# A change to a kernel

A Trainium2 kernel in Tile. Each change is traced through the code before it is run; then its result is given, and at the end why.

## The inputs

From the reference program:

~~~python
D_MODEL = 1024
BATCH = 1
SEQ = 1024
DEPTH = 1
DEC_BATCH = 1
DEC_SEQ = 32
PAST_LEN = 1024
CHUNK = 64
D_ATT = D_MODEL // 2
D_SSM = D_MODEL // 2
D_MIX = D_ATT + D_SSM
N_HEADS = D_ATT // 64
HEAD_DIM = 64
SSM_GROUP = 16
N_SSM_GROUPS = D_SSM // SSM_GROUP
STATE_DIM = 64
Q_BLOCK = 128
EPS = 1e-6
D_IN = 4 * D_ATT + 2 * D_SSM
kernel_name = 'hymba_s5_stickbreaking_stream_step'
~~~

The reference program's inputs, by name, type and shape:

~~~text
x_prompt: float32 [1, 1024, 1024]
x_sample: float32 [1, 32, 1024]
cache_k: float32 [1, 1, 1024, 8, 64]
cache_v: float32 [1, 1, 1024, 8, 64]
state_ssm_re: float32 [1, 1, 32, 64]
state_ssm_im: float32 [1, 1, 32, 64]
ln_g: float32 [1, 1024]
w_in: float32 [1, 1024, 3072]
ssm_a_re: float32 [1, 32, 64]
ssm_a_im: float32 [1, 32, 64]
ssm_log_dt: float32 [1, 32]
ssm_b_re: float32 [1, 32, 64, 16]
ssm_b_im: float32 [1, 32, 64, 16]
ssm_c_re: float32 [1, 32, 16, 64]
ssm_c_im: float32 [1, 32, 16, 64]
ssm_d: float32 [1, 512]
w_glu: float32 [1, 512, 512]
b_glu: float32 [1, 512]
g_att: float32 [1, 512]
g_ssm: float32 [1, 512]
w_out: float32 [1, 1024, 1024]
final_g: float32 [1024]
~~~

## The kernel

This version passes the check below. Parts that the changes do not touch are left out, as marked.

~~~python
import math
from contextlib import ExitStack
import concourse.bass as bass
import concourse.tile as tile
from concourse import mybir
from concourse._compat import with_exitstack
F32 = mybir.dt.float32
F32R = mybir.dt.float32r
BF = mybir.dt.bfloat16
I32 = mybir.dt.int32
AF = mybir.ActivationFunctionType
OP = mybir.AluOpType
D = 1024
TP = 1024
TS = 32
T = TP + TS
H = 8
KT = D // 128
EPS = 1e-6
TC = [(0, 256), (256, 384), (640, 416)]
NM = 416
NCH = 133
NB = 134
# ... lines 24 to 30 stand in the diff
               y_out, kT_out, vT_out, st_out):
    nc = tc.nc
    const = ctx.enter_context(tc.tile_pool(name="const", bufs=1))
    big = ctx.enter_context(tc.tile_pool(name="big", bufs=1))
    wst = ctx.enter_context(tc.tile_pool(name="wst", bufs=2))
    dram = ctx.enter_context(tc.tile_pool(name="dram", bufs=1, space=bass.MemoryType.DRAM))
    psum = ctx.enter_context(tc.tile_pool(name="psum", bufs=1, space=bass.MemoryType.PSUM))
    ctx.enter_context(tc.manual_schedule())
    def pt(tag, n):
        return psum.tile([128, 512], F32, name=tag, tag=tag, bufs=n)
    def p_pj():
        return pt("pj", 2)
    def p_z():
        return pt("z", 3)
    def p_tr():
        return pt("tr", 2)
    def p_pv():
        return pt("pv", 1)
    def act(out, in_, f=AF.Copy, **kw):
        nc.scalar.activation(out, in_, f, **kw)
    def tt(out, a, b, op, eng=None):
        (eng or nc.vector).tensor_tensor(out, a, b, op)
    def ts(out, a, s1, s2, o1, o2=None, eng=None):
        if o2 is None:
            (eng or nc.vector).tensor_scalar(out, a, s1, None, o1)
        else:
            (eng or nc.vector).tensor_scalar(out, a, s1, s2, o1, o2)
    lng = const.tile([128, KT], F32, name="lng")
    nc.sync.dma_start(lng, ln_g)
    xh = big.tile([128, KT, T], F32R, name="xh")
    xl = big.tile([128, KT, T], F32R, name="xl")
# ... lines 62 to 76 stand in the diff
    ident = const.tile([128, 128], F32, name="ident")
    identb = const.tile([128, 128], BF, name="identb")
    maskb = const.tile([128, 160], BF, name="maskb")
    ones = const.tile([128, 128], F32, name="ones")
    nc.vector.memset(ones, 1.0)
    gatt = const.tile([128, 4], F32, name="gatt")
    gssm = const.tile([128, 4], F32, name="gssm")
    bglu = const.tile([128, 4], F32, name="bglu")
    rsA = const.tile([128, 9], F32, name="rsA")
    rsS = const.tile([128, 9], F32, name="rsS")
    Q = {}
    def open_pair0():
        p0 = ctx.enter_context(tc.tile_pool(name="p0", bufs=1))
        Q["A"] = p0.tile([128, TP], F32R, name="qA")
        Q["K"] = p0.tile([128, TP], F32R, name="kA")
        qB[0] = p0.tile([128, TP], F32R, name="qB0")
        kB[0] = p0.tile([128, TP], F32R, name="kB0")
        kL[0] = p0.tile([128, TP], F32R, name="kL0")
        vS[0] = p0.tile([128, 8, 256], F32R, name="vS0")
        for nm in ("BDh", "BDl"):
            Q[nm] = p0.tile([128, 4, 128], F32R, name=nm)
            nc.gpsimd.memset(Q[nm].bitcast(F32), 0.0)
        Q["KSh"] = p0.tile([128, 4, TS], F32R, name="KSh")
        Q["KSl"] = p0.tile([128, 4, TS], F32R, name="KSl")
        Q["VS"] = p0.tile([TS, 4, 256], F32R, name="VS")
        Q["sqA"] = p0.tile([128, T], F32, name="sqA")
    qB, kB, kL, vS = {}, {}, {}, {}
    kvst = ctx.enter_context(tc.tile_pool(name="kvst", bufs=2))
    ssm_d = [dram.tile([128, T], F32, name=f"ssm_d{m}") for m in range(4)]
    att_d = [dram.tile([128, T], F32, name=f"att_d{m}") for m in range(4)]
    def rsqrt(out, src, inv_n, t1, t2):
        ts(t1, src, inv_n, EPS, OP.mult, OP.add)
# ... lines 109 to 112 left out
        ts(t2, t2, -0.5, 1.5, OP.mult, OP.add)
# ... lines 114 to 116 left out
    xin = tc.tile_pool(name="xin", bufs=1, side="right")
    xp = xin.__enter__()
    xr = {}
    def x_load(i):
        t0, n = TC[i]
        xr[i] = xp.tile([128, KT, n], F32, name=f"xr{i}")
        for k in range(0, KT, 4):
            nc.sync.dma_start(xr[i][:, k:k + 4], xTr[:, k:k + 4, t0:t0 + n])
    def x_split(i):
        t0, n = TC[i]
        for k in range(KT):
            c = xh[:, k, t0:t0 + n]
            act(c, xr[i][:, k, :n], scale=lng[:, k:k + 1])
            nc.vector.scalar_tensor_tensor(xl[:, k, t0:t0 + n], xr[i][:, k, :n], lng[:, k:k + 1], c,
                                           OP.mult, OP.subtract)
    def x_sq(i):
        sq = xr[i]
        act(sq, sq, AF.Square)
        tt(sq[:, 0:4], sq[:, 0:4], sq[:, 4:8], OP.add, nc.gpsimd)
        tt(sq[:, 0:2], sq[:, 0:2], sq[:, 2:4], OP.add)
        tt(sq[:, 0], sq[:, 0], sq[:, 1], OP.add)
    def x_rs(i):
        t0, n = TC[i]
        sq = xr[i]
        ps = p_z()
        nc.tensor.matmul(ps[:, :n], ones, sq[:, 0], start=True, stop=True)
        t1 = kvst.tile([128, NM], F32, name="kv_out")
        t2 = kvst.tile([128, NM], F32, name="kv_out")
        rsqrt(rsx[:, t0:t0 + n], ps[:, :n], 1.0 / D, t1[:, :n], t2[:, :n])
    x_load(0)
    w_load(0)
    x_load(1)
    x_load(2)
    nc.sync.dma_start(ident, consts_in[:, 0:128])
    cst = xp.tile([128, 160], F32, name="cst")
    nc.sync.dma_start(cst, consts_in[:, 128:288])
    nc.sync.dma_start(gatt, g_att)
    nc.sync.dma_start(gssm, g_ssm)
    nc.sync.dma_start(bglu, b_glu)
# ... lines 156 to 161 stand in the diff
            f[0] -= 1
        while later and later[0][0] <= 0:
            later.pop(0)[1]()
    def proj(ci, evac):
        wh, wl = hi_t.pop(ci), lo_t.pop(ci)
        for i, (t0, n) in enumerate(TC):
            ps = p_pj()
            for k in range(KT):
# ... lines 170 to 179 stand in the diff
        yield 0.0
        while later:
            yield 0.0
            run_later()
    def scaled(i, t0, n, ps, st):
        o = st.tile([128, NM], F32, name="kv_out")
        tt(o[:, :n], ps[:, :n], rsx[:, t0:t0 + n], OP.mult)
        return o
    def split_q(p, st):
        def evac(i, t0, n, ps):
            m = min(n, TP - t0)
            c = slice(t0, t0 + m)
            qo = scaled(i, t0, n, ps, st)
            qa, qb = Q["A"], qB[p % 2]
            act(qa[0:64, c], qo[0:64, :m])
            act(qb[64:128, c], qo[64:128, :m])
            tt(qa[64:128, c], qo[0:64, :m], qa[0:64, c], OP.subtract)
            tt(qb[0:64, c], qo[64:128, :m], qb[64:128, c], OP.subtract)
            if m < n:
                for hh in range(2):
                    r = slice(64 * hh, 64 * hh + 64)
                    s = 32 * (2 * (p % 2) + hh)
                    act(Q["BDh"][r, p, s:s + 32], qo[r, m:n])
                    tt(Q["BDl"][r, p, s:s + 32], qo[r, m:n], Q["BDh"][r, p, s:s + 32], OP.subtract)
        return evac
    def split_k(p, st):
        def evac(i, t0, n, ps):
            m = min(n, TP - t0)
            c = slice(t0, t0 + m)
            ko = scaled(i, t0, n, ps, st)
            nc.sync.dma_start(kT_out[p * 128:(p + 1) * 128, t0:t0 + n], ko[:, :n])
            ka, kb, kl = Q["K"], kB[p % 2], kL[p % 2]
            act(ka[0:64, c], ko[0:64, :m])
            act(kb[64:128, c], ko[64:128, :m])
            tt(kl[0:64, c], ko[0:64, :m], ka[0:64, c], OP.subtract)
            tt(kl[64:128, c], ko[64:128, :m], kb[64:128, c], OP.subtract)
            act(ka[64:128, c], ko[0:64, :m])
            act(kb[0:64, c], ko[64:128, :m])
            if m < n:
                act(Q["KSh"][:, p], ko[:, m:n])
                tt(Q["KSl"][:, p], ko[:, m:n], Q["KSh"][:, p], OP.subtract)
        return evac
    def split_v(p, st):
        def evac(i, t0, n, ps):
            vo = scaled(i, t0, n, ps, st)
            nc.sync.dma_start(vT_out[p * 128:(p + 1) * 128, t0:t0 + n], vo[:, :n])
            def fin():
                m = min(n, TP - t0)
                nb = m // 128
                pp = p_tr()
                for b in range(nb):
                    nc.tensor.transpose(pp[:, b * 128:(b + 1) * 128], vo[:, b * 128:(b + 1) * 128], ident)
                if m < n:
                    nc.tensor.transpose(pp[0:TS, nb * 128:(nb + 1) * 128], vo[:, m:n], ident)
                b0 = t0 // 128
# ... lines 235 to 241 stand in the diff
            act(dst[:, :, 192 * hh:192 * hh + 64], src[:, :, 64 * hh:64 * hh + 64])
        for hh in range(2):
            tt(dst[:, :, 64 + 64 * hh:128 + 64 * hh], src[:, :, 64 * hh:64 * hh + 64],
               dst[:, :, 192 * hh:192 * hh + 64], OP.subtract)
    def drain(g):
        for _ in g:
# ... lines 248 to 259 stand in the diff
            nc.vector.tensor_copy(identb, ident)
            nc.vector.tensor_copy(maskb, cst)
            xin.__exit__(None, None, None)
            y1 = s1.enter_context(tc.tile_pool(name="y1", bufs=1, side="right"))
            Y1["y"] = y1.tile([128, 4, T], F32, name="y_nat")
            Y1["sq"] = y1.tile([128, T], F32, name="sqS")
            Y1["g"] = y1.tile([128, 4, T], F32, name="tgs")
        s2 = s1.enter_context(ExitStack())
        ss = s2.enter_context(tc.tile_pool(name="ss", bufs=1))
        pin = ss.tile([128, 3, 16], F32, name="pin")
# ... lines 270 to 274 left out
        dst = ss.tile([128, 32], F32, name="dst")
        nc.sync.dma_start(dst, dsk)
# ... lines 277 to 283 left out
        def exp_(out, x, t1, t2):
            ts(t1, x, 1.4426950408889634, MAGIC, OP.mult, OP.add)
            ts(t1, t1, MAGIC, -126.0, OP.subtract, OP.max)
            ts(t1, t1, 127.0, None, OP.min)
            nc.vector.scalar_tensor_tensor(t2, t1, -0.693359375, x, OP.mult, OP.add)
            nc.vector.scalar_tensor_tensor(t2, t1, 2.12194440e-4, t2, OP.mult, OP.add)
            cs = [1.0 / math.factorial(i) for i in range(8, -1, -1)]
            ts(out, t2, cs[0], cs[1], OP.mult, OP.add)
            for c in cs[2:]:
                tt(out, out, t2, OP.mult)
                ts(out, out, c, None, OP.add)
            ts(t1, t1, 127.0, 8388608.0, OP.add, OP.mult)
# ... lines 296 to 298 left out
        def sincos(s_out, c_out, r, t1):
# ... lines 300 to 302 left out
            ts(t1, t1, math.pi / 2, None, OP.add)
            act(c_out, t1, AF.Sin)
        def cm(ore, oim, ar, ai, br, bi, t, eng=None):
            tt(ore, ar, br, OP.mult, eng)
            tt(t, ai, bi, OP.mult, eng)
            tt(ore, ore, t, OP.subtract, eng)
            tt(oim, ar, bi, OP.mult, eng)
            tt(t, ai, br, OP.mult, eng)
            tt(oim, oim, t, OP.add, eng)
        PW = ss.tile([128, 2, 16, 9], F32, name="PW")
        bb = ss.tile([128, 2, 16, 16], F32, name="bb")
        fin = ss.tile([128, 4, 16], F32, name="fin")
        m8, ph, pl = pv(), pv(), pv()
        def params():
# ... lines 317 to 322 left out
            ts(w1, ang, 1.0 / (2 * math.pi), MAGIC, OP.mult, OP.add)
            ts(w1, w1, MAGIC, None, OP.subtract)
# ... lines 325 to 327 left out
            for c in (c1, c2, c3):
                nc.vector.scalar_tensor_tensor(ang, w1, -c, ang, OP.mult, OP.add)
# ... lines 330 to 346 left out
            ts(w1, phi8, MAGIC, MAGIC, OP.add, OP.subtract)
            tt(phi8, phi8, w1, OP.subtract)
            ts(ph, phi8, MAGIC / 4096, MAGIC / 4096, OP.add, OP.subtract)
            tt(pl, phi8, ph, OP.subtract)
# ... lines 351 to 353 left out
            tt(den, w1, w2, OP.add)
            nc.vector.reciprocal(den, den)
            ts(ar1, PW[:, 0, :, 1], -1.0, None, OP.add)
# ... lines 357 to 359 left out
            tt(w1, w1, w2, OP.add)
# ... lines 361 to 363 left out
            tt(w1, w1, w2, OP.subtract)
# ... lines 365 to 370 left out
        def s_tables(m):
# ... lines 372 to 398 left out
            kb = kidx[:, None, :].to_broadcast([128, 4, NB])
# ... lines 400 to 411 left out
        def s_mats(m):
# ... lines 413 to 416 left out
            for r in range(2):
                pp = p_tr()
# ... lines 419 to 460 left out
        def s_states(m):
# ... lines 462 to 473 left out
            dec = ss.tile([128, 4, NB], F32, name="dec")
# ... lines 475 to 479 left out
            n1 = slice(1, NB)
# ... lines 481 to 501 left out
        def s_out(m):
# ... lines 503 to 525 left out
            nc.gpsimd.tensor_copy(Y1["y"][:, m, 0:TP].rearrange("p (n i) -> p i n", i=8), yj[:, ::-1, 0:128])
            nc.gpsimd.tensor_copy(Y1["y"][:, m, TP:T].rearrange("p (n i) -> p i n", i=8), yj[:, ::-1, 129:133])
        def gs_evac(m):
            def evac(i, t0, n, ps):
                zo = scaled(i, t0, n, ps, kvst)
                tg = Y1["g"][:, m, t0:t0 + n]
                act(tg, zo[:, :n], AF.Sigmoid)
                tt(tg, tg, zo[:, :n], OP.mult)
            return evac
        ev = {}
        def at_step(slot, k, f, *a):
            ev.setdefault((slot, k), []).append((f, a))
        def slot(i, g):
            for k, _ in enumerate(g):
                for f, a in ev.pop((i, k), []):
# ... lines 541 to 557 left out
        for m in range(4):
            slot(m, proj(U0 + m, u_evac(m)))
        slot(4, proj(GS0, gs_evac(0)))
        slot(5, proj(GS0 + 1, gs_evac(1)))
        nc.sync.dma_start(st_out, fin)
        s2.close()
        open_pair0()
        gl = s1.enter_context(tc.tile_pool(name="gl", bufs=1, side="right"))
# ... lines 566 to 568 left out
        def glu_w():
            for k in range(4):
                wgr = gl.tile([128, 512], F32, name="wgr", bufs=2)
                nc.sync.dma_start(wgr, w_glu[:, k])
                act(wgh[:, k], wgr)
                tt(wgl[:, k], wgr, wgh[:, k], OP.subtract)
        def glu_y(i):
# ... lines 576 to 579 left out
            tt(yl[:, :, :n], Y1["y"][:, :, t0:t0 + n], yh[:, :, :n], OP.subtract)
            YH[i] = yh, yl
        def glu(i):
            t0, n = TC[i]
            yh, yl = YH[i]
            for m in range(4):
                ps = p_z()
                for k in range(4):
                    for f, (a, b) in enumerate(((wgh, yh), (wgh, yl), (wgl, yh))):
                        nc.tensor.matmul(ps[:, :n], a[:, k, m * 128:(m + 1) * 128], b[:, k, :n],
                                         start=(k == 0 and f == 0), stop=(k == 3 and f == 2))
                sg = kvst.tile([128, NM], F32, name="kv_out")
                act(sg[:, :n], ps[:, :n], AF.Sigmoid, bias=bglu[:, m:m + 1])
                yv = Y1["y"][:, m, t0:t0 + n]
                tt(yv, yv, sg[:, :n], OP.mult)
                if m == 0:
                    tt(Y1["sq"][:, t0:t0 + n], yv, yv, OP.mult, nc.gpsimd)
                else:
                    tt(sg[:, :n], yv, yv, OP.mult, nc.gpsimd)
                    tt(Y1["sq"][:, t0:t0 + n], Y1["sq"][:, t0:t0 + n], sg[:, :n], OP.add, nc.gpsimd)
# ... lines 600 to 612 left out
        slot(6, proj(GS0 + 2, gs_evac(2)))
        slot(7, proj(GS0 + 3, gs_evac(3)))
        slot(8, proj(Q0, split_q(0, kvst)))
        slot(9, proj(Q0 + 1, split_k(0, kvst)))
        slot(10, proj(Q0 + 2, split_v(0, kvst)))
        def sums(rs, sq):
            pp = p_tr()
# ... lines 620 to 623 left out
            for b in range(9):
                n = min(128, T - 128 * b)
                nc.tensor.matmul(pp[:n, b:b + 1], sq[:, 128 * b:128 * b + n], ones[:, 0:1],
                                 start=True, stop=True)
            nc.vector.tensor_copy(s_[:, 0:8], pp[:, 0:8])
            nc.vector.tensor_copy(s_[0:TS, 8:9], pp[0:TS, 8:9])
            rsqrt(rs, s_, 1.0 / 512, a_, b_)
        sums(rsS, Y1["sq"])
    s3 = ctx.enter_context(ExitStack())
    at = s3.enter_context(tc.tile_pool(name="at", bufs=1))
    qB[1] = at.tile([128, TP], F32R, name="qB1")
    kB[1] = at.tile([128, TP], F32R, name="kB1")
    kL[1] = at.tile([128, TP], F32R, name="kL1")
    vS[1] = at.tile([128, 8, 256], F32R, name="vS1")
    NC_ = 2
# ... lines 639 to 650 stand in the diff
    SC = 1.0 / 8.0
    def z_tile(mms, width, dst, mask):
        ps = p_z()
        for i, (a, b, nn) in enumerate(mms):
            nc.tensor.matmul(ps[:, :nn], a, b, start=(i == 0), stop=(i == len(mms) - 1 and mask is None))
        if mask is not None:
# ... lines 657 to 693 stand in the diff
        pend = None
        nblk = 2 * (j + 1)
        vs = vS[p % 2]
        cnt = [0]
        def pv_mm(blocks, wh, wl):
            for kb, c0 in blocks:
                for w in (wh, wl):
                    nc.tensor.matmul(pvt[:, 0:256], vs[:, kb, 128 * h:128 * h + 128], w[:, c0:c0 + 256],
                                     start=(cnt[0] == 0), stop=(cnt[0] == 2 * nblk - 1))
                    cnt[0] += 1
            return len(blocks) * 2 * 262 / 2.4
        for kp in range(j + 1):
            last = kp == j
            pp = p_tr()
            k0, k1 = 2 * kp, 2 * kp + 1
            if last:
                lay = [(bb_, k1, 128), (ba, k0, 256), (bb_, k0, 384)]
                blocks = [(k1, 0), (k0, 256)]
            else:
                lay = [(ba, k0, 0), (bb_, k0, 128), (ba, k1, 256), (bb_, k1, 384)]
# ... lines 714 to 727 stand in the diff
        main = slice(64 * h, 64 * h + 64)
        oth = slice(64 - 64 * h, 128 - 64 * h)
        tmp = at.tile([128, 256], F32, name="pv_tmp")
        act(tmp[main, :n], pvt[oth, :n])
        tt(dst, pvt[main, :n], tmp[main, :n], OP.add)
    def chain(*gs):
# ... lines 734 to 825 stand in the diff
            tt(s[:, c], a, a, OP.mult, nc.gpsimd)
        else:
            t = kvst.tile([128, NM], F32, name="kv_out")
            n = c.stop - c.start
# ... lines 830 to 840 stand in the diff
            nc.vector.scalar_tensor_tensor(a, a, gatt[:, p:p + 1], sg[:, :m], OP.mult, OP.mult)
            nc.sync.dma_start(att_d[p][:, t0:t0 + m], a)
            if m < n:
                nc.vector.tensor_copy(tgaS[:, p], sg[:, m:n])
        return evac
    def gate_sample(p):
        a = attS[:, p]
# ... lines 848 to 854 stand in the diff
    def need(f):
        yield f
    def weave(main, fill):
        wait = [None, False]
        def step():
            if wait[0] is not None:
                if wait[0] not in flags:
                    return None
                wait[0] = None
            try:
                c = next(fill)
            except StopIteration:
                wait[1] = True
                return None
            if isinstance(c, str):
                wait[0] = c
                return 0.0
            return c
        have = 0.0
        for c in main:
            if isinstance(c, str):
                while c not in flags:
                    assert step() is not None, c
                have = 0.0
                continue
            have = min(have + c * ratio[0], 4000.0)
            while have > 0 and not wait[1]:
                d = step()
                if d is None:
                    break
# ... lines 885 to 910 stand in the diff
    s3.close()
    with ExitStack() as s4:
        ou = s4.enter_context(tc.tile_pool(name="ou", bufs=2))
        gf = ou.tile([128, D], F32, name="gf", bufs=1)
        nc.sync.dma_start(gf, bass.AP(tensor=final_g.tensor, offset=final_g.offset, ap=[[0, 128], [1, D]]))
        def blk(b):
            return min(128, T - 128 * b), slice(128 * b, min(T, 128 * b + 128))
        O, X, S = {}, {}, {}
        def load(b):
            n, tsl = blk(b)
            O[b] = ou.tile([128, 8, 128], F32, name="o", bufs=3)
            for m in range(4):
                nc.sync.dma_start(O[b][:, 4 + m, :n], ssm_d[m][:, tsl])
            for m in range(4):
                nc.sync.dma_start(O[b][:, m, :n], att_d[m][:, tsl])
            X[b] = ou.tile([128, D], F32, name="xx", bufs=3)
            nc.sync.dma_start(X[b][:n], xn[tsl])
        def split(b):
            n, _ = blk(b)
            S[b] = ou.tile([128, 8, 128], F32R, name="oh"), ou.tile([128, 8, 128], F32R, name="ol")
            for h in (1, 0):
                c = slice(4 * h, 4 * h + 4)
                act(S[b][0][:, c, :n], O[b][:, c, :n])
                tt(S[b][1][:, c, :n], O[b][:, c, :n], S[b][0][:, c, :n], OP.subtract)
        load(0)
        load(1)
        split(0)
        for b in range(9):
            n, tsl = blk(b)
            if b + 2 < 9:
                load(b + 2)
            oh, ol = S.pop(b)
            xx = X.pop(b)
            y = ou.tile([128, D], F32, name="y")
            for hf in range(2):
                cs = slice(512 * hf, 512 * hf + 512)
                for br, rs in ((1, rsS), (0, rsA)):
                    ps = p_z() if br else p_pj()
                    for k in range(4):
                        kk = 4 * br + k
                        for f, (a, w) in enumerate(((oh, xh), (ol, xh), (oh, xl))):
                            nc.tensor.matmul(ps[:n], a[:, kk, :n], w[:, kk, cs],
                                             start=(k == 0 and f == 0), stop=(k == 3 and f == 2))
                    nc.vector.scalar_tensor_tensor(y[:n, cs], ps[:n], rs[:n, b:b + 1],
                                                   (xx if br else y)[:n, cs], OP.mult, OP.add)
# ... lines 956 to 958 left out
            sq = ou.tile([128, D], F32, name="sqy")
            nc.scalar.activation(sq[:n], y[:n], AF.Square, accum_out=s2_[:n, 0:1])
            rsqrt(s2_[:n, 1:2], s2_[:n, 0:1], 1.0 / D, s2_[:n, 2:3], s2_[:n, 3:4])
            nc.vector.scalar_tensor_tensor(y[:n], y[:n], s2_[:n, 1:2], gf[:n], OP.mult, OP.mult)
            nc.sync.dma_start(y_out[tsl], y[:n])
def _layout(i):
    import numpy as np
    f = np.float32
    A = {k: np.asarray(v) for k, v in i.items()}
    x = np.concatenate([A["x_prompt"][0], A["x_sample"][0]], 0)
    perm = np.concatenate([m * 128 + np.arange(128).reshape(8, 16).T.reshape(-1) for m in range(4)])
    w = A["w_in"][0]
# ... lines 971 to 976 left out
    w_in = np.stack([a.reshape(8, 128, 128).transpose(1, 0, 2) for a in order])
    w_glu = A["w_glu"][0][perm][:, perm].reshape(4, 128, 512).transpose(1, 0, 2)
    wo = A["w_out"][0]
    w_out = np.concatenate([wo[:512], wo[512:][perm]], 0).reshape(8, 128, 1024).transpose(1, 0, 2)
    col = lambda a: a.reshape(-1, 128).T
    pair = lambda a: a.reshape(16, 2, 64).transpose(1, 2, 0).reshape(128, 16)
    prm = np.stack([pair(A["ssm_a_re"][0]), pair(A["ssm_a_im"][0]),
                    pair(np.repeat(A["ssm_log_dt"][0][:, None], 64, 1))], 1)
    h0 = np.stack([pair(A["state_ssm_re"][0, 0]), pair(A["state_ssm_im"][0, 0])], 1)
    pairc = lambda a: a.reshape(16, 2, 64, 16).transpose(1, 2, 0, 3).reshape(128, 16, 16)
    bmat = np.stack([pairc(A["ssm_b_re"][0]), pairc(A["ssm_b_im"][0])], 1)
    ct = [A[n][0].transpose(0, 2, 1) for n in ("ssm_c_re", "ssm_c_im")]
# ... lines 989 to 993 left out
    dsk[112:128] = A["ssm_d"][0].reshape(32, 16).T
# ... lines 995 to 1000 left out
    return {
        "xT": x.T, "xn": x, "w_in": w_in, "ln_g": col(A["ln_g"][0]),
        "kcT": A["cache_k"][0, 0].reshape(1024, 512).T, "vc": A["cache_v"][0, 0].reshape(1024, 512),
        "w_glu": w_glu, "b_glu": col(A["b_glu"][0][perm]), "w_out": w_out,
        "g_att": col(A["g_att"][0]), "g_ssm": col(A["g_ssm"][0][perm]), "final_g": A["final_g"],
# ... lines 1006 to 1008 left out
_OUTS = [("y_out", (T, D)), ("kT_out", (512, T)), ("vT_out", (512, T)), ("st_out", (128, 4, 16))]
def kernel(**inputs):
    import numpy as np
    import concourse.bacc as bacc
    from concourse.bass_utils import run_bass_kernel_spmd
    nc = bacc.Bacc("TRN2", target_bir_lowering=False, num_devices=1)
    arrays, args = {}, []
    for name, a in _layout(inputs).items():
        a = np.ascontiguousarray(a)
        arrays[f"in_{name}"] = a
        args.append(nc.dram_tensor(f"in_{name}", a.shape, mybir.dt.from_np(a.dtype), kind="ExternalInput").ap())
    for name, shape in _OUTS:
        args.append(nc.dram_tensor(name, shape, F32, kind="ExternalOutput").ap())
# ... lines 1022 to 1024 left out
    y, kT, vT, st = (np.asarray(r[n]) for n, _ in _OUTS)
# ... lines 1026 to 1031 left out
~~~

## The check

Each version is built for the chip and then run in the instruction-level simulator with its race detector on. The run must end, and the outputs must be finite and agree with the reference within bounds. A version can fail by a data race, a semaphore race, a deadlock, NaN or inf, wrong values, a read of memory that it has not written, or a refusal by the build. The simulator fills memory that was never written with NaN and refuses most reads of bytes that still belong to an earlier tile. Tile gives a tile its slot at its first write; tiles of one tag take their slots in the order in which the code first writes them, while other ready work may be reordered; a deadlock over slots is found when the kernel is built.

## Change 1, to the kernel above

~~~diff
--- before.py
+++ after.py
@@ -24,7 +24,8 @@
 MAGIC = 12582912.0
 NEG = -1e30
 CW = 1057
-RATIO = (1.2, 1.5, 1.3, 0.8)
+RATIO = (0.55, 1.1, 1.1, 1.1, 1.1, 1.1, 1.1, 0.7)
+VIRT = 1500.0
 @with_exitstack
 def hymba_step(ctx, tc, xT, xn, w_in, ln_g, kcT, vc, w_glu, b_glu, w_out, g_att, g_ssm, final_g,
                prm, h0, bmat, cvec, cbd, dsk, consts_in,
@@ -62,15 +63,17 @@
     raw_t, hi_t, lo_t = {}, {}, {}
     NWC = 24
     def w_load(ci):
-        r = wst.tile([128, KT, 128], F32, name="w_raw", bufs=1)
-        nc.scalar.dma_start(r, w_in[ci])
+        r = wst.tile([128, KT // 2, 128], F32, name="w_raw", bufs=1)
+        nc.scalar.dma_start(r, w_in[ci // 2][:, KT // 2 * (ci % 2):KT // 2 * (ci % 2 + 1)])
         raw_t[ci] = r
     def w_split(ci, eng=None):
-        h = wst.tile([128, KT, 128], F32R, name="w_hi")
-        l = wst.tile([128, KT, 128], F32R, name="w_lo")
+        if ci % 2 == 0:
+            hi_t[ci // 2] = wst.tile([128, KT, 128], F32R, name="w_hi")
+            lo_t[ci // 2] = wst.tile([128, KT, 128], F32R, name="w_lo")
+        c = slice(KT // 2 * (ci % 2), KT // 2 * (ci % 2 + 1))
+        h, l = hi_t[ci // 2][:, c], lo_t[ci // 2][:, c]
         act(h, raw_t[ci])
         tt(l, raw_t.pop(ci), h, OP.subtract, eng or nc.gpsimd)
-        hi_t[ci], lo_t[ci] = h, l
     U0, GS0, Q0 = 0, 4, 8
     QKV = {0: 8, 1: 11, 2: 15, 3: 19}
     GA = {0: 14, 1: 18, 2: 22, 3: 23}
@@ -156,6 +159,8 @@
     w_split(0, nc.vector)
     w_load(1)
     x_split(0)
+    w_split(1, nc.vector)
+    w_load(2)
     later = []
     def run_later():
         for f in list(later):
@@ -170,10 +175,10 @@
                 for a, b, f in ((wh, xh, 0), (wh, xl, 1), (wl, xh, 2)):
                     nc.tensor.matmul(ps[:, :n], a[:, k], b[:, k, t0:t0 + n],
                                      start=(k == 0 and f == 0), stop=(k == KT - 1 and f == 2))
-                if k == 5 and i == 0 and ci + 1 < NWC:
-                    w_split(ci + 1)
-                if k == 2 and i == 1 and ci + 2 < NWC:
-                    w_load(ci + 2)
+                if i < 2 and k == 4 and ci + 1 < NWC:
+                    w_split(2 * ci + 2 + i)
+                if k == 1 and i and 2 * ci + 2 + i < 2 * NWC:
+                    w_load(2 * ci + 2 + i)
                 yield 3 * (n + 6) / 2.4
                 run_later()
             evac(i, t0, n, ps)
@@ -235,7 +240,7 @@
                 stack_v(vS[p % 2][:, b0:b0 + nb], pp[:, :nb * 128].rearrange("p (b c) -> p b c", b=nb))
                 if m < n:
                     stack_v(Q["VS"][:, p:p + 1], pp[0:TS, nb * 128:(nb + 1) * 128].rearrange("p (b c) -> p b c", b=1))
-            later.append([2, fin])
+            later.append([5, fin])
         return evac
     def stack_v(dst, src):
         for hh in range(2):
@@ -248,12 +253,13 @@
             pass
     def wout_gen():
         for k in range(KT):
-            r = wst.tile([128, D], F32, name="w_raw", bufs=1)
-            nc.scalar.dma_start(r, w_out[:, k])
-            yield 1500.0
-            act(xh[:, k, 0:D], r)
-            tt(xl[:, k, 0:D], r, xh[:, k, 0:D], OP.subtract, nc.gpsimd)
-            yield 1500.0
+            for c in (slice(0, 512), slice(512, 1024)):
+                r = wst.tile([128, 512], F32, name="w_raw", bufs=1)
+                nc.scalar.dma_start(r, w_out[:, k, c])
+                yield 900.0
+                act(xh[:, k, c], r)
+                tt(xl[:, k, c], r, xh[:, k, c], OP.subtract, nc.gpsimd)
+                yield 900.0
     with ExitStack() as s1:
         Y1 = {}
         def open_y1():
@@ -639,12 +645,10 @@
     cbuf = [at.tile([128, CW], F32, name=f"cb{i}") for i in range(NC_)]
     for c in cbuf:
         nc.vector.memset(c[:, CW - 1:CW], 1.0)
-    lastH = at.tile([128, 512], F32R, name="lastH")
-    lastL = at.tile([128, 512], F32R, name="lastL")
-    nc.vector.memset(lastH[:, 0:128].bitcast(F32), 0.0)
-    nc.vector.memset(lastL[:, 0:128].bitcast(F32), 0.0)
     n_c = [0]
     attT = {}
+    flags = set()
+    ratio = [1.0]
     attS = at.tile([128, 4, TS], F32, name="attS")
     tgaS = at.tile([128, 4, TS], F32, name="tgaS")
     tga = {}
@@ -657,37 +661,51 @@
             nc.tensor.matmul(ps[:, width - mask.shape[1]:width], identb, mask, start=False, stop=True)
         act(dst[0], ps[:, :width], AF.Sigmoid, scale=-SC)
         act(dst[1], ps[:, :width], AF.Sigmoid, scale=SC)
-    def s1_tile(p, h, t):
-        n = 128 * (t + 1)
-        nm = 256 * (t // 2 + 1)
-        c = cbuf[n_c[0] % NC_]
+    def beta(n):
+        if n <= 512:
+            return at.tile([128, 512], F32, name="betaS", bufs=2)
+        return at.tile([128, CW - 1], F32, name="betaL", bufs=4)
+    def c_tile():
         n_c[0] += 1
-        be = at.tile([128, CW - 1], F32, name="beta", bufs=4)
+        return cbuf[n_c[0] % NC_]
+    def s1_unit(p, h, j, out):
         q = Q["A"] if h == 0 else qB[p % 2]
         k = Q["K"] if h == 0 else kB[p % 2]
         r = slice(64 * h, 64 * h + 64)
-        o = CW - 1 - n
-        qs = slice(128 * t, 128 * t + 128)
-        for s0 in range(0, nm, 512):
-            e = min(s0 + 512, nm)
-            w = min(e, n) - s0
-            mms = [(q[:, qs], k[:, s0:e], e - s0), (q[r, qs], kL[p % 2][r, s0:e], e - s0)]
-            z_tile(mms, w, (c[:, o + s0:o + s0 + w], be[:, s0:s0 + w]), maskb[:, 0:128] if s0 + w == n else None)
-            yield 2 * (e - s0 + 6) / 2.4 + 55
-        return c, be, n
+        nm = 256 * (j + 1)
+        fin = None
+        for t in (2 * j, 2 * j + 1):
+            n = 128 * (t + 1)
+            c, be = c_tile(), beta(n if t % 2 else n + 128)
+            out.append(be)
+            o = CW - 1 - n
+            qs = slice(128 * t, 128 * t + 128)
+            for s0 in range(0, nm, 512):
+                e = min(s0 + 512, nm)
+                w = min(e, n) - s0
+                mms = [(q[:, qs], k[:, s0:e], e - s0), (q[r, qs], kL[p % 2][r, s0:e], e - s0)]
+                z_tile(mms, w, (c[:, o + s0:o + s0 + w], be[:, s0:s0 + w]),
+                       maskb[:, 0:128] if s0 + w == n else None)
+                if fin is not None:
+                    s1_fin(*fin)
+                    fin = None
+                yield 2 * (e - s0 + 6) / 2.4 + 55
+            fin = c, be, n
+        s1_fin(*fin)
     def s1_fin(c, be, n):
         o = CW - 1 - n
         cc = c[:, o:CW - 1]
         nc.vector.tensor_tensor_scan(cc[:, ::-1], cc[:, ::-1], cc[:, ::-1], 1.0, OP.mult, OP.bypass)
         tt(be[:, :n], be[:, :n], c[:, o + 1:CW], OP.mult)
-    def wt_split(pp, c0, n, last=False):
-        if last:
-            wh, wl = lastH, lastL
-        else:
-            wh = at.tile([128, 512], F32R, name="wth", bufs=2)
-            wl = at.tile([128, 512], F32R, name="wtl", bufs=2)
-        act(wh[:, c0:n], pp[:, c0:n])
-        tt(wl[:, c0:n], pp[:, c0:n], wh[:, c0:n], OP.subtract)
+    def w_tiles():
+        return (at.tile([128, 512], F32R, name="wth", bufs=3), at.tile([128, 512], F32R, name="wtl", bufs=3))
+    def wt_split(pp, c0, n, nk=128):
+        wh, wl = w_tiles()
+        if c0:
+            for w in (wh, wl):
+                nc.gpsimd.memset(w[:, 0:c0].bitcast(F32), 0.0)
+        act(wh[:nk, c0:n], pp[:nk, c0:n])
+        tt(wl[:nk, c0:n], pp[:nk, c0:n], wh[:nk, c0:n], OP.subtract)
         return wh, wl
     def s3_unit(p, h, j, ba, bb_):
         pvt = p_pv()
@@ -714,14 +732,14 @@
                 blocks = [(k0, 0), (k1, 256)]
             for b, kb, c0 in lay:
                 nc.tensor.transpose(pp[:, c0:c0 + 128], b[:, 128 * kb:128 * kb + 128], ident)
-            wh, wl = wt_split(pp, 128 if last else 0, 512, last)
+            wh, wl = wt_split(pp, 128 if last else 0, 512)
             yield 121 * len(lay)
             if pend is not None:
                 yield pv_mm(*pend)
             pend = (blocks, wh, wl)
         yield pv_mm(*pend)
         combine(pvt, h, 256, attT[p][64 * h:64 * h + 64, 256 * j:256 * j + 256])
-        if h == 1 and j == 3:
+        if h == 1 and j == 1:
             flags.add(f"att{p}")
         yield 0.0
     def combine(pvt, h, n, dst):
@@ -734,92 +752,140 @@
         for g in gs:
             r = yield from g
         return r
-    prev = [None]
-    def attn(p):
-        attT[p] = at.tile([128, TP], F32, name="attT", bufs=2)
-        for h in range(2):
-            for j in range(4):
-                st = []
-                for t in (2 * j, 2 * j + 1):
-                    c, be, n = yield from s1_tile(p, h, t)
-                    if h == 0 and t == 7:
-                        flags.add(f"A{p}")
-                    if prev[0] is not None:
-                        g = prev[0]
-                        for i, x in enumerate(g):
-                            yield x
-                            if len(st) == 0 and i >= 2:
-                                break
-                        else:
-                            prev[0] = None
-                    s1_fin(c, be, n)
-                    st.append(be)
-                prev[0] = s3_unit(p, h, j, st[0], st[1])
-    def decode(qd):
-        if prev[0] is not None:
-            yield from prev[0]
-            prev[0] = None
-        c = cbuf[n_c[0] % NC_]
-        n_c[0] += 1
-        be = at.tile([128, CW - 1], F32, name="beta", bufs=4)
-        for seg in range(2):
-            mms = []
-            for pp_ in range(2):
-                p = 2 * qd + pp_
-                kr = at.tile([128, 512], F32, name="kc_raw")
-                nc.sync.dma_start(kr, kcT[p * 128:(p + 1) * 128, seg * 512:seg * 512 + 512])
-                kh = at.tile([128, 512], F32R, name="wth", bufs=2)
-                kl = at.tile([128, 512], F32R, name="wtl", bufs=2)
-                act(kh, kr)
-                tt(kl, kr, kh, OP.subtract)
-                mms += [(Q["BDh"][:, p], kh, 512), (Q["BDl"][:, p], kh, 512), (Q["BDh"][:, p], kl, 512)]
-            z_tile(mms, 512, (c[:, seg * 512:seg * 512 + 512], be[:, seg * 512:seg * 512 + 512]), None)
-            yield 6 * 216
+    def decode_s1(qd, out):
+        c, be = c_tile(), beta(CW - 1)
+        out.append(be)
+        raw = {}
+        def load(i):
+            p = 2 * qd + i % 2
+            raw[i] = at.tile([128, 512], F32, name="kc_raw")
+            nc.sync.dma_start(raw[i], kcT[p * 128:(p + 1) * 128, 512 * (i // 2):512 * (i // 2) + 512])
+        load(0)
+        yield 300.0
+        for i in range(4):
+            p = 2 * qd + i % 2
+            kh, kl = w_tiles()
+            kr = raw.pop(i)
+            act(kh, kr)
+            tt(kl, kr, kh, OP.subtract)
+            if i < 3:
+                load(i + 1)
+            yield 300.0
+            if i % 2 == 0:
+                ps = p_z()
+            bh, bl = Q["BDh"][:, p], Q["BDl"][:, p]
+            for n, (a, b) in enumerate(((bh, kh), (bl, kh), (bh, kl))):
+                nc.tensor.matmul(ps, a, b, start=(i % 2 == 0 and n == 0), stop=(i % 2 == 1 and n == 2))
+            if i % 2:
+                sg = slice(512 * (i // 2), 512 * (i // 2) + 512)
+                act(c[:, sg], ps, AF.Sigmoid, scale=-SC)
+                act(be[:, sg], ps, AF.Sigmoid, scale=SC)
+            yield 3 * 216.0
         mms = []
-        for pp_ in range(2):
-            p = 2 * qd + pp_
-            mms += [(Q["BDh"][:, p], Q["KSh"][:, p], 32), (Q["BDl"][:, p], Q["KSh"][:, p], 32), (Q["BDh"][:, p], Q["KSl"][:, p], 32)]
+        for p in (2 * qd, 2 * qd + 1):
+            bh, bl, kh, kl = Q["BDh"][:, p], Q["BDl"][:, p], Q["KSh"][:, p], Q["KSl"][:, p]
+            mms += [(bh, kh, 32), (bl, kh, 32), (bh, kl, 32)]
         z_tile(mms, 32, (c[:, 1024:1056], be[:, 1024:1056]), maskb[:, 128:160])
-        yield 7 * 55
+        yield 7 * 55.0
         s1_fin(c, be, CW - 1)
-        wT = []
+    def decode_s3(qd, be):
+        vst = vS[1]
+        raw = {}
+        def load(i):
+            g, p = i // 2, 2 * qd + i % 2
+            raw[i] = at.tile([128, 4, 128], F32, name="kc_raw")
+            nc.sync.dma_start(raw[i], vc[512 * g:512 * g + 512, p * 128:(p + 1) * 128]
+                              .rearrange("(b k) c -> k b c", k=128))
+        load(0)
+        yield 300.0
         for g in range(3):
+            nb = 4 if g < 2 else 1
+            nk = 128 if g < 2 else TS
             pp = p_tr()
+            for b in range(nb):
+                k0 = 512 * g + 128 * b
+                nc.tensor.transpose(pp[0:nk, b * 128:b * 128 + 128], be[:, k0:k0 + nk], ident)
+            wh, wl = wt_split(pp, 0, 128 * nb, nk=nk)
+            yield 121.0 * nb
             if g < 2:
-                for b in range(4):
-                    kb = 4 * g + b
-                    nc.tensor.transpose(pp[:, b * 128:b * 128 + 128], be[:, 128 * kb:128 * kb + 128], ident)
-                wh = at.tile([128, 512], F32R, name="wth", bufs=2)
-                wl = at.tile([128, 512], F32R, name="wtl", bufs=2)
-                act(wh, pp)
-                tt(wl, pp, wh, OP.subtract)
+                for i in (2 * g, 2 * g + 1):
+                    stack_v(vst[:, 4 * (i % 2):4 * (i % 2) + 4], raw.pop(i))
+                    if i < 3:
+                        load(i + 1)
+                    yield 300.0
+            pvt = p_pv()
+            for i in range(4):
+                pp_, h = divmod(i, 2)
+                for b in range(nb):
+                    v_ = (vst[:, 4 * pp_ + b] if g < 2 else Q["VS"][:, 2 * qd + pp_])[:, 128 * h:128 * h + 128]
+                    for n, w in enumerate((wh, wl)):
+                        nc.tensor.matmul(pvt[:, 32 * i:32 * i + 32], v_, w[0:nk, 128 * b + 32 * i:128 * b + 32 * i + 32],
+                                         start=(b == 0 and n == 0), stop=(b == nb - 1 and n == 1))
+            yield 8.0 * nb * 30
+            dst = attS[:, 2 * qd:2 * qd + 2]
+            tmp = at.tile([128, 2, 32], F32, name="pv_tmp")
+            pv4 = pvt[:, 0:128].rearrange("p (a h q) -> p h a q", h=2, q=32)
+            for h in range(2):
+                main, oth = slice(64 * h, 64 * h + 64), slice(64 - 64 * h, 128 - 64 * h)
+                act(tmp[main], pv4[oth, h])
+                o = dst[main] if g == 0 else tmp[main]
+                tt(o, pv4[main, h], tmp[main], OP.add)
+            if g:
+                tt(dst, dst, tmp, OP.add)
+            yield 200.0
+        flags.add(f"dec{qd}")
+    def pipeline():
+        units = []
+        for p in range(4):
+            for h in range(2):
+                units += [(p, h, j) for j in (3, 0, 2, 1)]
+            if p % 2:
+                units.append(("dec", p // 2))
+        live = []
+        def tail(u, out):
+            if u[0] == "dec":
+                yield from decode_s3(u[1], out[0])
             else:
-                nc.tensor.transpose(pp[0:TS, 0:128], be[:, 1024:1056], ident)
-                wh = at.tile([TS, 128], F32R, name="dwh2")
-                wl = at.tile([TS, 128], F32R, name="dwl2")
-                act(wh, pp[0:TS, 0:128])
-                tt(wl, pp[0:TS, 0:128], wh, OP.subtract)
-            wT.append((wh, wl))
-            yield 500
-        for pp_ in range(2):
-            p = 2 * qd + pp_
-            vst = vS[1]
-            for g in range(2):
-                vr = at.tile([128, 4, 128], F32, name="kc_raw")
-                nc.sync.dma_start(vr, vc[512 * g:512 * g + 512, p * 128:(p + 1) * 128]
-                                  .rearrange("(b k) c -> k b c", k=128))
-                stack_v(vst[:, 4 * g:4 * g + 4], vr)
-            for h in range(2):
-                hs = 32 * (2 * pp_ + h)
-                pvt = p_pv()
-                for kb in range(9):
-                    g, b = divmod(kb, 4)
-                    for i, w in enumerate(wT[g]):
-                        v_ = vst[:, kb, 128 * h:128 * h + 128] if kb < 8 else Q["VS"][:, p, 128 * h:128 * h + 128]
-                        nc.tensor.matmul(pvt[:, 0:TS], v_, w[:, b * 128 + hs:b * 128 + hs + 32],
-                                         start=(kb == 0 and i == 0), stop=(kb == 8 and i == 1))
-                yield 18 * 55
-                combine(pvt, h, TS, attS[64 * h:64 * h + 64, p])
+                yield from s3_unit(*u, *out)
+        for i, u in enumerate(units + [None, None]):
+            out = []
+            if u is None:
+                first = iter(())
+                n1 = 0
+            elif u[0] == "dec":
+                first = decode_s1(u[1], out)
+                n1 = 10
+            else:
+                p, h, j = u
+                if (h, j) == (0, 3):
+                    yield f"qkv{p}"
+                    attT[p] = at.tile([128, TP], F32, name="attT", bufs=2)
+                ratio[0] = RATIO[2 * p + h]
+                first = s1_unit(p, h, j, out)
+                n1 = 2 * (1 + j // 2)
+            second, n3 = iter(()), 0
+            if len(live) == 2 or u is None:
+                v = live.pop(0)
+                second = tail(*v)
+                n3 = 11 if v[0][0] == "dec" else v[0][2] + 3
+            a = b = 0
+            e1 = e3 = False
+            yield VIRT
+            while not (e1 and e3):
+                if not e1 and (e3 or a * n3 <= b * n1):
+                    a += 1
+                    x = next(first, None)
+                    e1 = x is None
+                else:
+                    b += 1
+                    x = next(second, None)
+                    e3 = x is None
+                if x is not None:
+                    yield x
+            if u is not None:
+                live.append((u, out))
+                if u[0] != "dec" and u[1:] == (0, 1):
+                    flags.add(f"A{u[0]}")
     def add_sq(p, c, a):
         s = Q["sqA"]
         if p == 0:
@@ -830,11 +896,18 @@
             tt(t[:, :n], a, a, OP.mult, nc.gpsimd)
             tt(s[:, c], s[:, c], t[:, :n], OP.add, nc.gpsimd)
     def ga_evac(p, st):
+        if p == 3:
+            tga[3] = wst.tile([128, TP], F32, name="tga", tag="w_hi")
         def evac(i, t0, n, ps):
             m = min(n, TP - t0)
             zo = scaled(i, t0, n, ps, st)
             sg = st.tile([128, NM], F32, name="kv_out")
             act(sg[:, :n], zo[:, :n], AF.Sigmoid)
+            if p == 3:
+                tt(tga[3][:, t0:t0 + m], sg[:, :m], zo[:, :m], OP.mult)
+                if m < n:
+                    tt(tgaS[:, p], sg[:, m:n], zo[:, m:n], OP.mult)
+                return
             tt(sg[:, :n], sg[:, :n], zo[:, :n], OP.mult)
             a = attT[p][:, t0:t0 + m]
             add_sq(p, slice(t0, t0 + m), a)
@@ -848,7 +921,6 @@
         add_sq(p, slice(TP, T), a)
         nc.vector.scalar_tensor_tensor(a, a, gatt[:, p:p + 1], tgaS[:, p], OP.mult, OP.mult)
         nc.sync.dma_start(att_d[p][:, TP:T], a)
-    flags = set()
     def flag(f):
         flags.add(f)
         yield 0.0
@@ -885,26 +957,24 @@
                 have -= d
         while not wait[1]:
             assert step() is not None or wait[1]
-    ratio = [1.0]
-    def set_ratio(r):
-        ratio[0] = r
-        yield 0.0
-    fills, mains = [], []
-    for p in range(4):
-        if p < 3:
-            b = QKV[p + 1]
-            if p == 2:
-                fills += [need("dec0")]
-            fills += [proj(b, split_v(p + 1, kvst)), need(f"A{p}"), proj(b + 1, split_q(p + 1, kvst)),
-                      proj(b + 2, split_k(p + 1, kvst)), flag(f"qkv{p + 1}")]
-        fills += [need(f"att{p}"), proj(GA[p], ga_evac(p, kvst))]
-        mains += [need(f"qkv{p}"), set_ratio(RATIO[p])]
+    fills = []
+    for p in range(3):
+        b = QKV[p + 1]
+        if p:
+            fills += [need(f"att{p - 1}"), proj(GA[p - 1], ga_evac(p - 1, kvst))]
         if p == 2:
-            mains += [decode(0), flag("dec0")]
-        mains += [attn(p)]
+            fills += [need("dec0")]
+        fills += [proj(b, split_v(p + 1, kvst)), need(f"A{p}"), proj(b + 1, split_q(p + 1, kvst)),
+                  proj(b + 2, split_k(p + 1, kvst)), flag(f"qkv{p + 1}")]
+    fills += [need("att2"), proj(GA[2], ga_evac(2, kvst)), proj(GA[3], ga_evac(3, kvst)), wout_gen()]
     flags.add("qkv0")
-    fills.append(wout_gen())
-    weave(chain(*mains, decode(1)), chain(*fills))
+    weave(pipeline(), chain(*fills))
+    for t0 in range(0, TP, 256):
+        c = slice(t0, t0 + 256)
+        a = attT[3][:, c]
+        add_sq(3, c, a)
+        nc.vector.scalar_tensor_tensor(a, a, gatt[:, 3:4], tga[3][:, c], OP.mult, OP.mult)
+        nc.sync.dma_start(att_d[3][:, c], a)
     for p in range(4):
         gate_sample(p)
     sums(rsA, Q["sqA"])
~~~

### Trace

1. Hunks in order.
- RATIO gets 8 entries and VIRT is added.
- `w_load`/`w_split` move half weights; `w_raw` is 2048 B, bufs=1.
- Setup adds split(1) and load(2).
- `proj` moves its split/load steps.
- `fin` delay goes from 2 to 5.
- `wout_gen` works in halves.
- `lastH/lastL` go; `flags` and `ratio` move up.
- `s1_unit`, `betaS` (bufs=2) and `betaL` (4) are new, and `wth/wtl` go from 2 to 3.
- Flag att moves to j == 1.
- `decode_s1`, `decode_s3` and `pipeline` replace `attn`/`decode`.
- `tga[3]` takes tag `w_hi`.
- The fills list is rebuilt, and a final gate loop is added for pair 3.

2. Weight halves. Setup performs load 0, split 0, load 1, split 1, load 2. In proj(0), i=0 k=4 runs split(2); i=1 k=1 load(3); i=1 k=4 split(3); i=2 k=1 load(4). proj(11) does split 24, load 25, split 25, load 26. proj(22) does split 46, load 47, split 47, and 48 fails `< 2 * NWC`. proj(23) does none. `hi_t.pop(ci)` comes after both halves are emitted. The projection order is 11,12,13,14,15..18,19,20,21,22,23, so every pop finds its key. Closed.

3. `w_raw` has one slot. Each DMA follows, in code order, the two readers of the previous half. `wout_gen` repeats that with [128,512], also 2048 B. It starts after proj 23, the last xh/xl reader before the output stage. Closed.

4. `tga[3]`. The tile() call happens while the list is built, but its first write is in evac i=0 of proj 23. Then one `w_hi` slot holds weights 23 and the slot of weights 22 is free. Both are 4096 B. The final loop reads columns 0..1023, written as 0:256, 256:640, 640:1024. Sample columns go to `tgaS[:, 3]` before `gate_sample`. `add_sq(3)` follows p=0's first write of sqA. Closed.

5. Do c buffers collide? In `s1_unit` tile 2j uses one buffer and 2j+1 the other; the first is finished after the next z_tile, the second at the end. The next unit takes the first again, already finished. Column CW-1 stays 1.0, since writes stop at CW-2. Decode writes 0:1024 and 1024:1056 before its scan. Closed.

6. Masking for the last key pair. `wt_split(pp, 128, 512)` memsets w[:,0:128] in each new tile through a F32 view, on GpSimd in SBUF, then writes 128:512. `pv_mm` reads 0:256 and 256:512, all written. For nk=32, rows 0:32 and columns 0:128 are written and `w[0:nk, ...]` reads exactly those. Closed.

7. Decode layout. i = 2*pp_+h and BD columns start at 32*(2*(p%2)+hh), so transposed columns 32i:32i+32 match. `vst[:, 4*(i%2)...]` holds four blocks per pair, and the loads use g=i//2, the same order. `pv4` unfolds (a h q) correctly; g=0 writes attS and g=1,2 add. The four accumulation groups of one bank run one after another. By the Trainium skill's PSUM page, a start clears bits and leaves data, so finished groups stay. The two-step z accumulation in `decode_s1` holds its own bank across yields. Closed.

8. Stale values across units. `A{p}` is set after (p,0,1), the last h=0 unit, so Q["A"] and Q["K"] are rewritten afterwards. split_v(2) follows att0; split_v(3) follows att1 and dec0, and dec0 uses vS[1] after pair 1's last s3. Decode 0 needs pairs 0 and 1, both projected. `proj` drains `later` before its flag. Closed.

9. `wth` slots. While `decode_s1` runs beside `s3_unit`, live tiles are the pending one, the new one and kh: three, matching bufs=3. `kc_raw` reloads follow its readers. Closed.

10. `betaL`: unit i and unit i-2 take 2+2=4 slots; around decode the count is 3. `betaS`: units (0),(1) alternate, so unit i's first tile is written while both tiles of unit i-2 are still unread. Does this lock? Unit 3 (j=1) with tail unit 1 (j=0): the ScalarE write of beta waits; next in code TensorE does three transposes that are unit 1's only beta reads. They need one `tr` bank, free from earlier work. The slots are freed and ScalarE goes on.

11. Harder case: unit 5 (j=0), tail unit 3 (j=1), n1=2, n3=4. Order is first, second, second, first. Betas free after the second transpose group, with ScalarE stopped, so both `tr` banks are filled. Either fits unless a `fin` takes a third bank between. Main cost before unit 5 gives fill 15350*0.55 + 6088*1.1 ≈ 15100, and proj 11 is 10740 long: its fins are over. Unit 9's window has fill stopped at att0. At unit 13 fill is about 23187 at most against 21480 for projections 14 and 15: over. Pair 2's j=0 unit has decode as tail; near unit 20 a fin may fall in, but its tail is j=0 and needs one bank. Unit 22 comes after proj 19. Pair 3 has no split_v. Each wait ends.

12. Does fin's delay of 5 hold `kv_out` too long? During weave one vo waits at a time and the main stream uses none. The events in slot 10 are left out; the printed glu takes one such tile at a time.

13. Space, bytes per partition:
- xh/xl 67584, rsx 4224, const about 1860, wst 18432, kvst 3328, p0 42112.
- at: 12288+8192+8512+1024+8192+16896+4096+12288+2048+1024 = 74560.
- The sum is about 212100 against about 208 KiB. It fits by under 1 KiB, with the change adding 8192-4096-2048-1024 = 1024. Left-out lines could hold little more.

14. Weighing. The forecast is a pass. The riskiest access is the first write of `betaS` in a j=0 unit; it is closed by `nc.tensor.transpose(pp[:, c0:c0 + 128], ...)` in the tail's first two steps, which need only the two `tr` banks. Remaining doubt: the slot wait crossing program order, then the space margin.

Verdict before the run: it passes the check (chance of passing: 69 in 100).

### Result

The version passed the check.

## Why change 1 passed

A near version deadlocked:

~~~text
DeadlockException: Deadlock detected!
Tile kc_raw_4186 (needed by I-4187, InstDMACopy from kernel.py::765) is waiting for a slot of tag 'kc_raw' (without tag= or offset=, a tile's tag is its name) of pool 'at' (bufs=1); all of that tag's slots are held by kc_raw_4156.
Tile wth_4182 (needed by I-4184, InstActivation from kernel.py::51) is waiting for a slot of tag 'wth' (without tag= or offset=, a tile's tag is its name) of pool 'at' (bufs=2); all of that tag's slots are held by wth_4134, wth_4175.
If the tiles on a line above must be live at the same time, raise bufs= for their tag or give some of them another tag.
  line 1096, in kernel: with tile.TileContext(nc) as tc:
~~~

From that version to this one:

~~~diff
--- before.py
+++ after.py
@@ -646,8 +646,4 @@
     for c in cbuf:
         nc.vector.memset(c[:, CW - 1:CW], 1.0)
-    lastH = at.tile([128, 512], F32R, name="lastH")
-    lastL = at.tile([128, 512], F32R, name="lastL")
-    nc.vector.memset(lastH[:, 0:128].bitcast(F32), 0.0)
-    nc.vector.memset(lastL[:, 0:128].bitcast(F32), 0.0)
     n_c = [0]
     attT = {}
@@ -702,10 +698,11 @@
         nc.vector.tensor_tensor_scan(cc[:, ::-1], cc[:, ::-1], cc[:, ::-1], 1.0, OP.mult, OP.bypass)
         tt(be[:, :n], be[:, :n], c[:, o + 1:CW], OP.mult)
-    def wt_split(pp, c0, n, last=False, nk=128):
-        if last:
-            wh, wl = lastH, lastL
-        else:
-            wh = at.tile([128, 512], F32R, name="wth", bufs=2)
-            wl = at.tile([128, 512], F32R, name="wtl", bufs=2)
+    def w_tiles():
+        return (at.tile([128, 512], F32R, name="wth", bufs=3), at.tile([128, 512], F32R, name="wtl", bufs=3))
+    def wt_split(pp, c0, n, nk=128):
+        wh, wl = w_tiles()
+        if c0:
+            for w in (wh, wl):
+                nc.gpsimd.memset(w[:, 0:c0].bitcast(F32), 0.0)
         act(wh[:nk, c0:n], pp[:nk, c0:n])
         tt(wl[:nk, c0:n], pp[:nk, c0:n], wh[:nk, c0:n], OP.subtract)
@@ -736,5 +733,5 @@
             for b, kb, c0 in lay:
                 nc.tensor.transpose(pp[:, c0:c0 + 128], b[:, 128 * kb:128 * kb + 128], ident)
-            wh, wl = wt_split(pp, 128 if last else 0, 512, last)
+            wh, wl = wt_split(pp, 128 if last else 0, 512)
             yield 121 * len(lay)
             if pend is not None:
@@ -743,5 +740,5 @@
         yield pv_mm(*pend)
         combine(pvt, h, 256, attT[p][64 * h:64 * h + 64, 256 * j:256 * j + 256])
-        if h == 1 and j == 3:
+        if h == 1 and j == 1:
             flags.add(f"att{p}")
         yield 0.0
@@ -768,6 +765,5 @@
         for i in range(4):
             p = 2 * qd + i % 2
-            kh = at.tile([128, 512], F32R, name="wth", bufs=2)
-            kl = at.tile([128, 512], F32R, name="wtl", bufs=2)
+            kh, kl = w_tiles()
             kr = raw.pop(i)
             act(kh, kr)
~~~

The narrowest place is the pairing of `decode_s1` with the tail `s3_unit(1, 1, 2)`. With `n1 = 10` and `n3 = 5`, `pipeline` emits:
- the tail's first `wt_split`
- the first `kh` and its matmuls
- the tail's second `wt_split`
- the second `kh` and its matmuls
- only then `pv_mm` of the first `wt_split` tile

Three `wth` tiles are therefore live. `bufs=3` in `w_tiles` holds them. Each later `wt_split` follows the `pv_mm` of the older pending tile, and each `kh` follows the previous one's matmuls, so a fourth is not needed.

The near version had `bufs=2`. Its message shows `wth_4182`, needed by an activation, waiting on `wth_4134` and `wth_4175`. Likely these are the second `kh` and the two tail tiles. TensorE, taken in code order, reaches the `kh` matmuls before the `pv_mm` that would free a tile. `kc_raw_4186` waits on `kc_raw_4156`, likely because `act(kh, kr)` and the subtraction after it have not read the older tile.

Removing `lastH`/`lastL` sends the masked blocks through the same tag. The new `memset` fills their columns 0:128, which `pv_mm` reads. The deciding rule, that a tile needs a free slot at its first write, comes from the message and the stated check.

On a chip. No chip run of this version is shown, and a pass in the simulator leaves that open.

The trace in hindsight. Step 9 decided it: "the pending one, the new one and kh: three, matching bufs=3" is exactly the limit the near run exposes, though it did not run the emission order. Step 14 ranked `betaS` as riskiest; the near run shows the `wth` tag failing instead. Step 11's 23187 against 21480 rests on an estimate of fill progress, and steps 12 and 13 lean partly on left-out lines. The pass settles that the `betaS` waits end, that the pools fit and that the `fin` delay of 5 is harmless in this build. The sums recount: `at` 74560, total about 212100, growth 1024 bytes.

To carry over. When two generators that share a tile tag are interleaved, run the emission order by hand and count tiles written whose last reader is not yet emitted; compare that peak with `bufs`, and see whether the freeing matmul stands behind one that needs the waiting tile.
